# A change to a kernel

A Trainium2 kernel in raw Bass. Each change is traced through the code before it is run; then its result is given, and at the end why.

## The inputs

From the reference program:

~~~python
D_MODEL = 1024
BATCH = 1
SEQ = 512
DEPTH = 2
CHUNK = 64
N_MIXERS = 2
HEAD_SIZE = 64
N_HEADS = D_MODEL // HEAD_SIZE
D_FF = 4 * D_MODEL
CONV_WIDTH = 3
D_DECAY_LORA = 64
D_AAA_LORA = 64
D_MV_LORA = 32
D_GATE_LORA = 160
N_CONV_LAYERS = (DEPTH + 1) // 2
N_RWKV_LAYERS = DEPTH // 2
N_VRES = max(N_RWKV_LAYERS - 1, 0)
N_MOD = 6
NORM_EPS = 1e-6
GN_EPS = 64e-5
DEPTH_2 = 1
N_MEM = 256
RET_HEADS = 4
RET_DV = D_MODEL // 2 // RET_HEADS
RET_DK = RET_DV // 2
RET_QK_W = RET_HEADS * RET_DK
RET_V_W = RET_HEADS * RET_DV
DIFF_HEADS = 4
DIFF_DH = D_MODEL // 2 // DIFF_HEADS // 2
DIFF_DV = 2 * DIFF_DH
DIFF_QK_W = DIFF_HEADS * 2 * DIFF_DH
DIFF_V_W = DIFF_HEADS * DIFF_DV
MIX_W = RET_V_W + DIFF_V_W
IN_COLS = 2 * RET_QK_W + 2 * RET_V_W + 2 * DIFF_QK_W + DIFF_V_W
XATTN_HEADS = 4
XATTN_DH = D_MODEL // XATTN_HEADS
D_FF_2 = ((8 * D_MODEL // 3 + 127) // 128) * 128
RET_CHUNK = 128
Q_BLOCK = 128
ROPE_BASE = 10000.0
EPS = 1e-6
_drawn_inputs = setup_inputs
def setup_inputs(seed=0):
    out = dict(first_inputs(seed))
    for name, value in second_inputs(seed + 1).items():
        if name != "x":
            out[name + "_2"] = value
    return out
def setup_inputs(seed=0):
    import zlib
    import numpy as np
    out = dict(_drawn_inputs(seed))
    spreads = {}
    factors = {'rw_w1': 8.0,
     'rw_w2': 8.0,
     'rw_a0': 6.881,
     'rw_a1': 6.792,
     'rw_a2': 6.791,
     'rw_k_k': 2.892,
     'rw_ln_w': 6.559,
     'rw_ln_b': 8.0,
     'ffn1_norm_2': 6.202,
     'mix_norm_2': 3.218,
     'ret_out_norm_2': 8.0,
     'diff_lq1_2': 4.721,
     'diff_lk1_2': 8.0,
     'diff_out_norm_2': 25.355,
     'xattn_norm_2': 8.0,
     'mem_norm_2': 8.0,
     'ffn2_norm_2': 21.338,
     'final_norm_2': 8.016}
    for name, (base, spread) in spreads.items():
        noise = np.random.default_rng([zlib.crc32(name.encode()), seed]).standard_normal(out[name].shape)
        drawn = base * np.exp(spread * noise) if base else spread * noise
        out[name] = __import__('jax').numpy.asarray(drawn.astype(out[name].dtype))
    for name, factor in factors.items():
        out[name] = (out[name] * factor).astype(out[name].dtype)
    return out
~~~

## The kernel

This version passes the check below. Parts that the changes do not touch are left out, as marked.

~~~python
from contextlib import ExitStack
import math
from concourse import mybir
F32 = mybir.dt.float32
F32R = mybir.dt.float32r
U32 = mybir.dt.uint32
ALU = mybir.AluOpType
ACT = mybir.ActivationFunctionType
AX = mybir.AxisListType.X
MUL, ADD, SUB, MAXO = ALU.mult, ALU.add, ALU.subtract, ALU.max
VECS = ["g00", "g01", "g10", "g11", "final_g", "cw0", "cw1", "cw2",
        "mu0", "mu1", "mu2", "mu3", "mu4", "mu5", "w0", "a0", "k_k", "k_a", "r_k", "ln_w", "ln_b",
        "ffn1_norm", "mix_norm", "xattn_norm", "mem_norm", "ffn2_norm", "final_norm",
        "ret_norm", "diff_norm"]
VOFF = {n: 8 * i for i, n in enumerate(VECS)}
# ... lines 16 to 28 left out
KIND = {n: k for n, k, _, _ in PROJ}
BLOCKS = {n: nb for n, _, nb, _ in PROJ}
DEPTH_K = {n: kc for n, _, _, kc in PROJ}
# ... lines 32 to 40 left out
WANT = pieces()
FIRST = {}
LAST = {}
for _u, _p in enumerate(WANT):
# ... lines 45 to 49 left out
SLOT = {u: (i - SPLIT.index(HALT)) % NSPLIT for i, u in enumerate(SPLIT)}
EARLIER = {u: SPLIT[i - NSPLIT] for i, u in enumerate(SPLIT) if i >= NSPLIT and not HALT <= u < HALT + NSPLIT}
POOLED = range(FIRST["w_in"] + 8, LAST["w_in"] + 1)
def steps(name):
    for u in range(FIRST[name], LAST[name] + 1):
        _, kind, a, k0, n = WANT[u]
# ... lines 56 to 58 left out
        else:
            mms = [(a * n + i, k0, i) for i in range(n)]
            ended = [m for m, _, _ in mms] if k0 == DEPTH_K[name] - 1 else []
# ... lines 62 to 71 left out
        self.counted = True
        self.count = dict.fromkeys(self.sems, 0)
    def up(self, sem, *events, by=1):
        self.count[sem] += by
        for e in events:
            self.value[e] = (self.sems[sem], self.count[sem])
        return self.sems[sem], by
    def at(self, *event):
        return self.value[event] if self.counted else (None, 0)
class Waits:
    def __init__(self, eng):
        self.eng = eng
        self.passed = {}
    def wait_ge(self, sem, value):
        if self.eng is not None and self.passed.get(sem.name, 0) < value:
            self.passed[sem.name] = value
            self.eng.wait_ge(sem, value)
class Counted:
    def then_inc(self, sem, by):
        return self
    def same(self, *a, **k):
        return self
    matmul = transpose = activation = tensor_tensor = tensor_scalar = scalar_tensor_tensor = same
    tensor_copy = reciprocal = memset = copy_predicated = tensor_tensor_reduce = same
    tensor_tensor_scan = tensor_reduce = dma_start = nop = same
class Banks:
    def __init__(self):
        self.place = {}
        self.again()
    def again(self):
        self.turn = 0
        self.before = {}
        self.held = set()
    def take(self, key, hold=False):
        while self.turn in self.held:
            self.turn = (self.turn + 1) % 8
        b = self.turn
        self.turn = (b + 1) % 8
        if hold:
            self.held.add(b)
        earlier, self.before[b], self.place[key] = self.before.get(b), key, b
        return b, earlier
    def take_two(self, key, hold=False):
        while self.turn % 2 or self.turn in self.held or self.turn + 1 in self.held:
            self.turn = (self.turn + 1) % 8
        b = self.turn
        self.turn = (b + 2) % 8
        earlier = [self.before[i] for i in (b, b + 1) if i in self.before]
        self.before[b] = self.before[b + 1] = key
        self.place[key] = b
        if hold:
            self.held |= {b, b + 1}
        return b, earlier
    def release(self, key, n=1):
        for i in range(n):
            self.held.discard(self.place[key] + i)
SC = -math.exp(-0.5)
LAMBDA_INIT = 0.8 - 0.6 * math.exp(-0.3 * 0)
MIXES = [(3, 0), (1, "d"), (4, "a"), (5, "g"), (2, 0), (0, 1)]
MIXED = [t + f for f in range(8) for t in (8, 16)] + list(range(24, 32))
MIX_V = [0, 0, 0, 0, 0, 1, 2, 2, 5, 5, 5, 4]
KEY_STEPS = {"da1": range(0, 4), "ga1": range(4, 6), "gb1": range(6, 9)}
def key_order():
    at = [[] for _ in range(25)]
    for f in range(8):
        at[f].append(("mix", 40 + f))
    for f, i in enumerate([1, 2, 4, 5, 7, 8, 9, 10]):
        at[i].append(("decay", f))
        at[i + 1].append(("ex", f))
        at[i + 2].append(("factor", f))
    for f, i in enumerate([8, 8, 9, 9, 10, 11, 12, 13]):
        at[i].append(("key", f))
    for f, i in enumerate([12, 12, 13, 13, 14, 14, 16, 16]):
        at[i].append(("lead", f))
    for hf, i in enumerate([10, 14]):
        at[i].append(("sums", hf))
        at[i + 1].append(("root", hf))
        at[i + 2].append(("inverse", hf))
        for f in range(4):
            at[i + 2 + f].append(("spread", 4 * hf + f))
# ... lines 152 to 184 stand in the diff
    return out + [("gate", 7)]
SCAN = scan_order()
ITEMS = [(h, q) for h in range(4) for q in range(4)]
IN_ORDER = [0, 1, 2, 3, 4, 5, 6, 7, 12, 16, 20, 13, 17, 21, 14, 18, 22, 15, 19, 23, 8, 9, 10, 11]
OUT_ORDER = [("ret", 0), ("ret", 1), ("ret", 2), ("diff", 0), ("diff", 1), ("diff", 2), ("ret", 3), ("diff", 3)]
STORE = {("ret", 0): 0, ("ret", 1): 2, ("ret", 2): 1, ("ret", 3): 3, ("diff", 0): 12, ("diff", 1): 13, ("diff", 2): 14, ("diff", 3): 15}
HEADS = [("ret", 0), ("ret", 1), ("ret", 2), ("ret", 3), ("diff", 0), ("diff", 1), ("diff", 2), ("diff", 3)]
SUMS = {"ret": HEADS[0:4], "diff": HEADS[4:7], "last": HEADS[7:8]}
SUMS_OF = {x: b for b, xs in SUMS.items() for x in xs}
FIRST_COL = {"ret": 0, "diff": 16, "last": 28}
DSCORE = [5, 6, 7, 7, 8, 9, 9, 10, 11, 11, 12, 12, 13, 14, 14, 15]
DREAD = [10, 13, 15, 18]
def attention_order():
    at = [[] for _ in range(30)]
    for k in range(4):
        at[0].append(("rot", k))
    at[0].append(("vt", 4))
    at[1] += [("vt", 5), ("vt", 6)]
    at[2].append(("vt", 7))
    at[4].append(("lam",))
    for n in range(16):
        at[2 + n // 2].append(("read", n))
        if n % 4 == 3:
            hh = n // 4
            at[[5, 6, 9, 10][hh]].append(("store", "ret", hh))
            at[[6, 7, 10, 11][hh]].append(("sum", "ret", hh))
    for n in range(16):
        at[DSCORE[n] + 1].append(("share", n))
        at[DSCORE[n] + 2].append(("turn", n))
    for hh in range(4):
        at[5 + 3 * hh].append(("vt", 20 + hh))
        at[DREAD[hh]] += [("dread", hh), ("store", "diff", hh)]
        at[DREAD[hh] + 1].append(("sum", "diff", hh))
        at[15 + hh].append(("gsig", hh))
        at[16 + hh].append(("gate", hh))
    for n in range(16):
        at[1 + n // 2].append(("score", n))
        at[DSCORE[n]].append(("dscore", n))
    at[12].append(("root", "ret"))
    at[13] += [("spread", "ret", 0), ("spread", "ret", 1)]
    at[14] += [("spread", "ret", 2), ("spread", "ret", 3)]
    at[17].append(("root", "diff"))
    at[18] = [("out", 0), ("out", 1)] + at[18] + [("out", 2)] + [("spread", "diff", hh) for hh in range(3)]
    at[19] += [("out", 3), ("out", 4), ("root", "last")]
    at[20] += [("out", 5), ("out", 6)]
    at[21] += [("spread", "diff", 3), ("out", 7)]
    for f in range(8):
        at[20 + f // 2].append(("msq", f))
    at[24].append(("msum",))
    at[25].append(("mspread",))
    for f in range(0, 8, 2):
        at[26 + f // 2] += [("mt", f), ("mt", f + 1), ("ml", f), ("ml", f + 1)]
    at[29].append(("mend",))
    return at
ATTENTION = attention_order()
XSCORE = [2, 2, 3, 3, 4, 4, 5, 5, 6, 6, 7, 7, 8, 8, 9, 9]
def memory_order():
    at = [[] for _ in range(20)]
    for k in range(8):
        at[k // 3].append(("mv", k))
    for hh in range(4):
        at[XSCORE[4 * hh + 3] + 3].append(("read", hh))
    for n in range(16):
        at[XSCORE[n] + 2].append(("turn", n))
    for n in range(16):
        at[XSCORE[n] + 1].append(("share", n))
    for n in range(16):
        at[XSCORE[n]].append(("score", n))
    return at
MEMORY = memory_order()
RESIDUAL = {"cw_out": ("x0", "c", "m0"), "mw2_0a": ("c", "c2", None), "mw2_0b": ("c2", "r", "r"),
            "w_o": ("back", "m", "m1"), "mw2_1a": ("m", "m2", None), "mw2_1b": ("m2", "fg", "fg"),
            "f1d": ("f1", "at", "at"), "w_out": ("at", "xa", "xa"), "wo": ("xa", "f2", "f2"),
            "f2d": ("f2", "end", "end")}
GATE = {"cw_out": (0, 2), "mw2_0a": (0, 5), "mw2_0b": (0, 5), "w_o": (1, 2), "mw2_1a": (1, 5), "mw2_1b": (1, 5),
        "f1d": 0.5, "w_out": 1.0, "wo": 1.0, "f2d": 0.5}
GAINS = {"mw2_1b": "fg1", "f1d": "mix_norm", "wo": "ffn2_norm"}
def build(nc, D, out):
    ctx = ExitStack()
    with ctx:
# ... lines 265 to 318 left out
        MX = [[at_("M%d%s" % (i, n), WK + 16416 + 32768 * i + 16384 * j, [128, 8, 512], F32R) for j, n in enumerate("HL")]
# ... lines 320 to 376 left out
        mP = lambda lv: over(msk[:, 320 + 32 * lv:352 + 32 * lv], 8)
        q4 = lambda x: x.rearrange("p (j t) -> p j t", j=4)
        q2 = lambda x: x.rearrange("p (j t) -> p j t", j=2)
# ... lines 380 to 408 left out
        def gate(name, m):
# ... lines 410 to 419 left out
        def pe_program(pe, on):
# ... lines 421 to 430 left out
            def total(tag, src=acc):
                o = bank("norm", tag)
# ... lines 433 to 439 left out
                t.then_inc(*S.up("mm_norm", ("full", "norm", tag)))
            def spread(tag, col=0, part="rb"):
# ... lines 442 to 447 left out
            def norm(tag):
                total(tag)
                spread(tag)
                if tag in TWICE:
                    spread(tag, 0, "rb2")
            def high(key):
                return (HIGH[key[0]], *key[1:])
            def dense(name, x, ready, n=512, after=None, mid=None):
                o = {}
                for u, mms, ended in steps(name):
# ... lines 458 to 460 left out
                    for i, (m, k, c) in enumerate(mms):
# ... lines 462 to 479 left out
                    if apart:
# ... lines 481 to 483 left out
                        for i, (m, k, c) in enumerate(mms):
# ... lines 485 to 494 left out
            def turn(o, x, events, sem, cols=4):
# ... lines 496 to 499 left out
            norm("a")
            dense("cw_in", h, lambda k: ("HL", "a", k))
            dense("cw_out", hm, lambda k: ("zlo", k))
            for layer in (0,):
                norm("m0")
# ... lines 505 to 508 left out
            norm("r")
# ... lines 510 to 520 left out
            for k in range(8):
                for p, x in enumerate("da"):
# ... lines 523 to 529 left out
            for m in range(8):
                for p, name in enumerate(("dw2", "aw2")):
# ... lines 532 to 535 left out
            def keys(i):
                for what, f in KEYS[i]:
                    if what == "sums":
                        o = bank("sums", f)
# ... lines 540 to 544 left out
                        t.then_inc(*S.up("mm_mixer", ("full", "sums", f)))
                    if what == "spread":
# ... lines 547 to 561 left out
            def pair_bank(part, c, hf, lv=0):
                return taken_two(part, c, lv) if hf else bank_two(part, c, lv)
            def group(c, hf, part):
# ... lines 565 to 569 left out
                if part in ("pa", "pk"):
                    o, x = bank_two(part, c, hf), A if part == "pa" else K
                    for i, f in enumerate(fs):
# ... lines 573 to 578 left out
                elif part == "px":
                    o = pair_bank("px", c, hf)
                    for i, f in enumerate(fs):
# ... lines 582 to 586 left out
                    if hf:
                        t.then_inc(*S.up("mm_scan", ("full", "px", c)))
                elif part == "w":
                    o = bank("w", c, hf)
                    on.wait_ge(*S.at("Mak", c, hf))
                    for i, f in enumerate(fs):
# ... lines 593 to 598 left out
                    turned(c, hf, -1)
                else:
                    lv = int(part[1:])
                    if part[0] == "p":
                        o = pair_bank("p", c, hf, lv)
                        on.wait_ge(*S.at("XT", c))
                        on.wait_ge(*S.at("T", c, hf, lv - 1))
                        for i in range(4):
                            for p in range(2):
                                for u in range(2):
                                    n, m, h = 512 * u + 256 * hf + 64 * i, 128 * i + 64 * u, home(p, u)
                                    at = 128 * hf + 32 * i
                                    t = pe.matmul(o[half(u), p, at:at + 32], XT[h, n:n + 64], odd(T[h, m:m + 64], 2 << lv),
                                                  start=True, stop=True)
                        if hf:
                            t.then_inc(*S.up("mm_scan", ("full", "p", c, lv)))
                    if part[0] == "q":
                        o = pair_bank("q", c, hf, lv)
                        on.wait_ge(*S.at("TT", c, hf, lv - 1))
                        on.wait_ge(*S.at("P", c, lv))
# ... lines 619 to 625 left out
                        if hf:
                            t.then_inc(*S.up("mm_scan", ("full", "q", c, lv)))
                    if part[0] == "t":
                        turned(c, hf, lv)
# ... lines 630 to 638 left out
            def turned(c, hf, lv):
                T = units(Tb[c % 3], hf)
                o = bank("tt", c, hf, lv)
                on.wait_ge(*S.at("T", c, hf, lv))
                turn(o, lambda i: T[:, 128 * i:128 * i + 128], [("full", "tt", c, hf, lv)], "mm_scan")
            def through(c, u, part):
# ... lines 645 to 649 left out
                if part == "ls" and cc:
                    for hf in range(2):
                        o = bank("ls", cc, hf)
# ... lines 653 to 656 left out
                        t.then_inc(*S.up("mm_scan", ("full", "ls", cc, hf)))
# ... lines 658 to 663 left out
                if part == "u":
# ... lines 665 to 673 left out
                    for hf in range(2 if cc < 7 else 0):
                        o = bank("state", cc, hf, hold=True)
                        on.wait_ge(*S.at("turned", "at", c, u))
                        on.wait_ge(*S.at("turned", "kt", c, u))
# ... lines 678 to 685 left out
                if part == "state":
                    for hf in range(2):
                        o = taken("state", cc, hf)
# ... lines 689 to 692 left out
                        t.then_inc(*S.up("mm_scan", ("full", "state", cc, hf)))
                        B.release(("state", cc, hf))
# ... lines 695 to 703 left out
            def group_norm(c, part):
                if part == "sums":
# ... lines 706 to 710 left out
                if part == "spread":
# ... lines 712 to 734 left out
            for x in SCAN:
                if x[0] == "norm":
                    group_norm(*x[1:])
                if x[0] == "gate":
                    gate_out(x[1])
                if x[0] == "turned":
                    tokens_first(*x[1:])
                if x[0] == "turn":
                    for u in range(2):
                        o = bank("vt", x[1], u)
# ... lines 745 to 750 left out
                        t.then_inc(*S.up("mm_scan", ("full", "vt", x[1], u)))
                if x[0] == "bonus" and x[2] == 1:
                    f = x[1]
                    on.wait_ge(*S.at("bn", f))
                    o = bank("bonus", f)
                    pe.matmul(o, bones[:, :], sqt[f % 2], start=True, stop=True).then_inc(*S.up("mm_scan", ("full", "bonus", f)))
                if x[0] == "group":
                    group(*x[1:])
                if x[0] == "through":
                    through(*x[1:])
# ... lines 761 to 763 left out
            norm("m1")
# ... lines 765 to 768 left out
            def norm_within(tag):
                def after(i):
                    if i == 0:
                        total(tag)
                    if i == 2:
                        spread(tag)
                return after
            def norms_within(i):
                if i == 0:
                    total("fg")
                    on.wait_ge(*S.at("acc2", 7))
                    o = bank("norm", "fg2")
                    for c in range(4):
                        t = pe.matmul(o[:, c:c + 1], acc2[:, 128 * c:128 * c + 128], ones[:, 0:1], start=True, stop=True)
                    t.then_inc(*S.up("mm_norm", ("full", "norm", "fg2")))
                if i == 2:
                    spread("fg")
                    spread("fg2", 4)
# ... lines 787 to 790 left out
            def attend(what, *x):
# ... lines 792 to 796 left out
                if what == "vt":
                    k = x[0]
                    o = bank("turned", k)
                    on.wait_ge(*S.at("P", k))
                    turn(o, lambda j: P(k)[:, 128 * j:128 * j + 128], [("full", "turned", k)], "mm_attn")
# ... lines 802 to 809 left out
                if what == "read":
                    n = x[0]
                    hh, q = ITEMS[n]
                    if q == 0:
                        bank("o", "ret", hh, hold=True)
                        on.wait_ge(*S.at("vt", 4 + hh))
# ... lines 816 to 830 left out
                if what == "turn":
# ... lines 832 to 834 left out
                    turn(o, lambda j: EB[n % 5][0][:, 128 * j:128 * j + 128], [("full", "dt", n)], "mm_attn", ITEMS[n][1] + 1)
                if what == "dread":
                    hh = x[0]
                    o = bank("o", "diff", hh, hold=True)
                    on.wait_ge(*S.at("vt", 20 + hh))
# ... lines 840 to 857 left out
                if what == "root":
                    B.release(("hn", *x))
                if what == "spread":
# ... lines 861 to 868 left out
                if what == "msum":
                    o = bank("norm", "mem")
# ... lines 871 to 873 left out
                    t.then_inc(*S.up("mm_norm", ("full", "norm", "mem")))
# ... lines 875 to 883 left out
            def attend_in(first):
                def mid(i, place, places):
                    if i >= first and i - first + (18 if first == 0 else 0) < len(ATTENTION):
                        row = ATTENTION[i - first + (18 if first == 0 else 0)]
                        for j, x in enumerate(row):
                            if (j + 1) * places // (len(row) + 1) == place:
# ... lines 890 to 893 left out
            def norm_beside(i):
                if i == 1:
                    total("xa")
                if i == 3:
                    spread("xa")
            def recall(what, n):
                if what == "mv":
                    o = bank("mv", n)
                    on.wait_ge(*S.at("kv", 8 + n))
                    turn(o, lambda j: VFm[:, n, 128 * j:128 * j + 128], [("full", "mv", n)], "mm_attn", 2)
# ... lines 904 to 911 left out
                if what == "turn":
                    o = bank("xt", n)
                    on.wait_ge(*S.at("xshared", n))
                    turn(o, lambda j: EBx[:, n % 4, 128 * j:128 * j + 128], [("full", "xt", n)], "mm_attn", 2)
# ... lines 916 to 926 left out
            def recall_in(first):
                def mid(i, place, places):
                    row = MEMORY[first + i]
                    for j, x in enumerate(row):
                        if (j + 1) * places // (len(row) + 1) == place:
# ... lines 932 to 937 left out
            norm("end")
        def act_program(act, on):
# ... lines 940 to 966 left out
            def dense(name, evac=None, after=None):
                limit = HALT if FIRST[name] < HALT else len(WANT)
                for u, _, ended in steps(name):
# ... lines 970 to 975 left out
            def root(tag):
                on.wait_ge(*S.at("full", "norm", tag))
                on.wait_ge(*S.at("eps"))
                act.activation(r4[:, 0:4], taken("norm", tag)[:, 0:4], ACT.Sqrt, scale=1.0 / 1024,
                               bias=one).then_inc(*S.up("a_norm", ("root", tag), ("free", "norm", tag)))
            def spread(tag, o=rstd):
# ... lines 982 to 984 left out
            def norm(tag):
                root(tag)
                spread(tag)
            def norm_within(tag):
                def after(i):
                    if i == 0:
                        root(tag)
                    if i == 2:
                        spread(tag)
# ... lines 994 to 998 left out
            def residual(name):
                def evac(m):
                    _, to, tag = RESIDUAL[name]
# ... lines 1002 to 1027 left out
            norm("a")
# ... lines 1029 to 1052 left out
            def mlp(layer):
                warm(ACT.Sqrt)
                norm("m%d" % layer)
# ... lines 1056 to 1090 left out
            norm("r")
# ... lines 1092 to 1122 left out
            for m in range(8):
                on.wait_ge(*S.at("full", "dw2", m))
                on.wait_ge(*S.at("kept"))
                act.activation(X[:, m], taken("dw2", m), ACT.Sigmoid, bias=vc("w0", m)).then_inc(*S.up("a_evac", ("sg", m), ("free", "dw2", m)))
# ... lines 1127 to 1129 left out
            def keys(i):
                for what, f in KEYS[i]:
# ... lines 1132 to 1142 left out
                    if what == "key":
# ... lines 1144 to 1147 left out
                        if f >= 4:
                            on.wait_ge(*S.at("full", "sums", 0))
# ... lines 1150 to 1158 left out
                    if what == "root":
# ... lines 1160 to 1169 left out
            def group(c, hf, part):
                g = 2 * c + hf
                if part == "w":
                    dst = q2(Wkb[c % 3])[:, :, 256 * hf:256 * hf + 256]
                    moved(dst, q2(taken("w", c, hf)), "w", c, hf, event=("w", c, hf))
                    moved(TTb[g % 4], taken("tt", c, hf, -1), "tt", c, hf, -1, event=("TT", c, hf, -1))
                elif part[0] == "t":
                    lv = int(part[1:])
                    moved(TTb[g % 4], taken("tt", c, hf, lv), "tt", c, hf, lv, event=("TT", c, hf, lv))
            def tokens_first(c, part):
                x = A if part == "at" else K
                on.wait_ge(*S.at("bn", 7))
                for u in range(2):
                    moved(x[:, :, 128 * c + 64 * u:128 * c + 64 * u + 64], by64(taken(part, c, u)), part, c, u,
                          event=("turned", part, c, u))
            def through(c, u, part):
# ... lines 1186 to 1190 left out
                if part == "ls" and cc:
# ... lines 1192 to 1194 left out
            def group_norm(c, part):
                if part == "squares":
                    if c:
                        on.wait_ge(*S.at("full", "gsum", c - 1))
                    else:
                        on.wait_ge(*S.at("full", "bonus", 7))
                    on.wait_ge(*S.at("Y", c, 1))
                    act.activation(gsq, pair(c), ACT.Square).then_inc(*S.up("a_scan", ("gsq", c)))
                if part == "root":
# ... lines 1204 to 1206 left out
            for x in SCAN:
                if x[0] == "norm":
                    group_norm(*x[1:])
                if x == ("gate_in",):
# ... lines 1211 to 1214 left out
                if x[0] == "gate_weights":
                    ahead(HALT - 2 + x[1], len(WANT))
                if x[0] == "turned":
                    tokens_first(*x[1:])
                if x[0] == "bonus" and x[2] == 2:
# ... lines 1220 to 1222 left out
                if x[0] == "turn":
                    f = x[1]
                    for u in range(2):
                        dst = VT[:, :, 128 * f:128 * f + 256].rearrange("p c (a b t) -> p b a c t", a=2, b=2)[:, u]
                        moved(dst, taken("vt", f, u).rearrange("p (a c t) -> p a c t", a=2, c=4), "vt", f, u, event=("VT", f, u))
                if x[0] == "group":
                    group(*x[1:])
                if x[0] == "through":
                    through(*x[1:])
# ... lines 1232 to 1239 left out
            def norms_within(i):
                if i == 0:
                    root("fg")
                    on.wait_ge(*S.at("ms2"))
                    act.activation(r4[:, 4:8], r4[:, 4:8], ACT.Sqrt, scale=1.0 / 1024, bias=one).then_inc(*S.up("a_norm", ("root2",)))
                    warm(ACT.Sigmoid)
                if i == 2:
                    on.wait_ge(*S.at("acc2", 7))
                    spread("fg", r1)
                    spread("fg2")
# ... lines 1250 to 1270 left out
            def attend(what, *x):
                if what == "vt":
                    k = x[0]
                    dst, c = (rvT, k - 4) if k < 8 else (dvT, k - 20)
                    on.wait_ge(*S.at("full", "turned", k))
                    act.activation(dst[:, :, 128 * c:128 * c + 128], q4(taken("turned", k)),
                                   ACT.Copy).then_inc(*S.up("a_attn", ("vt", k), ("free", "turned", k)))
# ... lines 1278 to 1289 left out
                if what == "dscore":
# ... lines 1291 to 1294 left out
                    elif n < 2:
                        on.wait_ge(*S.at("vt", 5 + 2 * n))
                    elif n == 2:
# ... lines 1298 to 1312 left out
                if what == "turn":
# ... lines 1314 to 1323 left out
                if what == "root":
# ... lines 1325 to 1347 left out
                if what == "msum":
                    on.wait_ge(*S.at("full", "norm", "mem"))
                    act.activation(r4[:, 0:2], taken("norm", "mem")[:, 0:2], ACT.Sqrt, scale=1.0 / 1024,
                                   bias=one).then_inc(*S.up("a_norm", ("root", "mem"), ("free", "norm", "mem")))
# ... lines 1352 to 1367 left out
            def norm_beside(i):
                if i == 1:
                    root("xa")
                if i == 3:
                    spread("xa")
# ... lines 1373 to 1381 left out
            def recall(what, n):
                if what == "mv":
                    on.wait_ge(*S.at("full", "mv", n))
                    act.activation(MV[:, :, 128 * n:128 * n + 128], q2(taken("mv", n)[:, 0:256]),
# ... lines 1386 to 1393 left out
                if what == "turn":
# ... lines 1395 to 1398 left out
                    act.activation(PTx[:, hh % 2, :, 128 * i:128 * i + 128], q2(taken("xt", n)[:, 0:256]),
# ... lines 1400 to 1413 left out
            root("end")
        def dve_program(dve, on):
# ... lines 1416 to 1427 left out
            def dense(name, evac=None, after=None):
                limit = HALT if FIRST[name] < HALT else len(WANT)
                for u, _, ended in steps(name):
# ... lines 1431 to 1450 left out
            def inverse(tag):
                on.wait_ge(*S.at("root", tag))
# ... lines 1453 to 1467 left out
            def residual(name):
                def evac(m):
# ... lines 1470 to 1477 left out
                    dve.scalar_tensor_tensor(out=X[:, m], in0=taken(name, m), scalar=gate(name, m), in1=X[:, m], op0=MUL,
# ... lines 1479 to 1569 left out
            def hidden(name):
                def evac(m):
                    x = tmp_[:, m % 4]
                    on.wait_ge(*S.at("mhi", name, m))
                    dve.tensor_tensor(x, x, x, MUL).then_inc(*S.up("v_evac", ("t2", name, m)))
                    on.wait_ge(*S.at("t2", name, m))
                    dve.tensor_tensor(HM[:, 1, m], x, HM[:, 0, m].bitcast(F32), SUB).then_inc(*S.up("v_in", ("mlo", name, m)))
                return evac
            def mlp(layer, after=None):
# ... lines 1579 to 1585 left out
                def within(i):
# ... lines 1587 to 1590 left out
                    elif after:
# ... lines 1592 to 1596 left out
            on.wait_ge(*S.at("full", "norm", "r"))
# ... lines 1598 to 1601 left out
            def mix_sum(t):
                mu, i, f = *MIXES[t // 8], t % 8
                split = t // 8 in (0, 4, 5)
                x = ML[i][:, f] if split else MW[i][:, f]
                on.wait_ge(*S.at("mixa", t))
                on.wait_ge(*S.at("pad"))
                dve.scalar_tensor_tensor(out=x, in0=H[:, f, 0:512], scalar=vc("mu%d" % mu, f), in1=x, op0=MUL,
                                         op1=ADD).then_inc(*S.up("v_mix", ("mixb" if split else "xlo", t)))
# ... lines 1610 to 1662 left out
            def keys(i):
                for what, f in KEYS[i]:
# ... lines 1665 to 1687 left out
                    if what in ("root", "inverse"):
                        u = ur[:, 32 * f:32 * f + 32]
                        if what == "root":
                            on.wait_ge(*S.at("full", "sums", f))
                            dve.tensor_scalar(u, taken("sums", f)[:, 0:32], 1e-24, None, MAXO).then_inc(*S.up("v_mix", ("mx", f), ("free", "sums", f)))
# ... lines 1693 to 1710 left out
            def group(c, hf, part):
                g = 2 * c + hf
                T, Pm, XT = units(Tb[c % 3], hf), Pb[c % 2], XTb[c % 2]
                if part in ("pa", "pk"):
# ... lines 1715 to 1717 left out
                    if part == "pa":
                        on.wait_ge(*S.at("R", 7))
                        dve.tensor_tensor(fj(T), near, m1, MUL).then_inc(*S.up("v_scan", ("T0", c, hf)))
                        dve.tensor_tensor(jf(units(Mbrb[c % 3], hf)), far, mR, MUL).then_inc(*S.up("v_scan", ("br", c, hf), ("free", "pa", c, hf)))
                        on.wait_ge(*S.at("T0", c, hf))
                        dve.tensor_tensor(by64(T), by64(T), id2, ADD).then_inc(*S.up("v_scan", ("T", c, hf, -1)))
                    else:
                        dve.tensor_tensor(jf(Makb[g % 4]), near, mA, MUL).then_inc(*S.up("v_scan", ("Mak", c, hf)))
                        dve.tensor_tensor(jf(units(Mkrb[c % 3], hf)), far, mR, MUL).then_inc(*S.up("v_scan", ("Mkr", c, hf), ("free", "pk", c, hf)))
                if part == "px" and hf:
                    on.wait_ge(*S.at("full", "px", c))
                    o = taken_two("px", c, 0).rearrange("p q (f t) -> p q f t", t=64)
                    dve.tensor_tensor(XT.rearrange("p (q f t) -> p q f t", q=2, t=64), o, mT, MUL).then_inc(
                        *S.up("v_scan", ("XT", c), ("free", "px", c, 0)))
                if part[0] == "p" and part[1:].isdigit() and hf:
                    lv = int(part[1:])
                    on.wait_ge(*S.at("full", "p", c, lv))
                    o = taken_two("p", c, lv)[:, :, 0:256].rearrange("p u (f t) -> p u f t", t=32)
                    dve.tensor_tensor(Pm.rearrange("p (u f t) -> p u f t", u=2, t=32), o, mP(lv),
                                      MUL).then_inc(*S.up("v_scan", ("P", c, lv), ("free", "p", c, lv)))
                if part[0] == "q" and hf:
                    lv = int(part[1:])
                    n = 2 << lv
                    x = Tb[c % 3].rearrange("p (f j m two b) -> p j f m two b", f=8, j=2, two=2, b=n)[:, :, :, :, 1]
                    on.wait_ge(*S.at("full", "q", c, lv))
                    o = taken_two("q", c, lv)[:, :, 0:256].rearrange("p j (f m b) -> p j f m b", f=8, b=n)
                    dve.tensor_tensor(x[:, 0], x[:, 0], o[:, 0], ADD).then_inc(*S.up("v_scan", ("half", c, lv)))
                    dve.tensor_tensor(x[:, 1], x[:, 1], o[:, 1], ADD).then_inc(
                        *S.up("v_scan", ("T", c, 0, lv), ("T", c, 1, lv), ("free", "q", c, lv)))
            def through(c, u, part):
                cc = 2 * c + u
                Wk = Wkb[c % 3]
                if part == "ls" and cc:
                    for hf in range(2):
                        on.wait_ge(*S.at("w", c, hf))
                        on.wait_ge(*S.at("full", "ls", cc, hf))
                        dst = Wk[:, 512 * u + 256 * hf:512 * u + 256 * hf + 256]
                        dve.tensor_tensor(dst, dst, taken("ls", cc, hf)[:, 0:256], ADD).then_inc(
                            *S.up("v_scan", ("wk", cc, hf), ("free", "ls", cc, hf)))
# ... lines 1757 to 1768 left out
                if part == "state":
                    on.wait_ge(*S.at("fce"))
                    for hf in range(2):
                        fb = fct[:, 4 * hf:4 * hf + 4, cc:cc + 1].to_broadcast([128, 4, 64])
                        x = ST[:, 256 * hf:256 * hf + 256]
                        o = taken("state", cc, hf)[:, 0:256]
                        on.wait_ge(*S.at("full", "state", cc, hf))
                        if cc:
                            dve.tensor_tensor(x, x, o, ADD).then_inc(*S.up("v_scan", ("S0", cc, hf), ("free", "state", cc, hf)))
                            on.wait_ge(*S.at("S0", cc, hf))
                            dve.tensor_tensor(by64(x), by64(x), fb, MUL).then_inc(*S.up("v_scan", ("S", cc, hf)))
                        else:
                            dve.tensor_tensor(by64(x), by64(o), fb, MUL).then_inc(*S.up("v_scan", ("S", cc, hf), ("free", "state", cc, hf)))
            def group_norm(c, part):
                if part == "root":
# ... lines 1784 to 1786 left out
                if part == "apply":
# ... lines 1788 to 1797 left out
            for x in SCAN:
                if x[0] == "norm":
                    group_norm(*x[1:])
                if x == ("gate_in",):
# ... lines 1802 to 1804 left out
                if x[0] == "gate_weights":
                    ahead(HALT - 2 + x[1], len(WANT))
                if x[0] == "bonus":
                    f = x[1]
                    if x[2] == 0:
                        on.wait_ge(*S.at("R", f))
                        on.wait_ge(*S.at("K2", f))
                        if f >= 2:
                            on.wait_ge(*S.at("full", "bonus", f - 2))
                        dve.scalar_tensor_tensor(out=sqt[f % 2], in0=R[:, f], scalar=vc("r_k", f), in1=K[:, f], op0=MUL,
                                                 op1=MUL).then_inc(*S.up("v_scan", ("bn", f)))
                    if x[2] == 2:
                        on.wait_ge(*S.at("full", "bonus", f))
                        on.wait_ge(*S.at("full", "vt", f // 2 * 2, 1))
                        dve.tensor_tensor(V[:, f], V[:, f], taken("bonus", f), MUL).then_inc(*S.up("v_scan", ("V2", f), ("free", "bonus", f)))
                if x[0] == "group":
                    group(*x[1:])
                if x[0] == "through":
                    through(*x[1:])
# ... lines 1824 to 1838 left out
            def norms_within(i):
                ra, rb = r4[:, 0:4], r4[:, 4:8]
                if i == 0:
# ... lines 1842 to 1845 left out
                    on.wait_ge(*S.at("full", "norm", "fg2"))
                    dve.tensor_tensor(rb, rb, taken("norm", "fg2")[:, 0:4], MUL).then_inc(*S.up("v_norm", ("ms2",), ("free", "norm", "fg2")))
                    on.wait_ge(*S.at("root2"))
# ... lines 1849 to 1888 left out
            def attend(what, *x):
# ... lines 1890 to 1945 left out
                if what == "root":
# ... lines 1947 to 1950 left out
                if what == "spread":
# ... lines 1952 to 1958 left out
                if what == "gate":
# ... lines 1960 to 1972 left out
                if what == "msum":
                    on.wait_ge(*S.at("root", "mem"))
# ... lines 1975 to 2043 left out
            inverse("end")
            on.wait_ge(*S.at("full", "rb", "end"))
            for f in range(8):
                on.wait_ge(*S.at("X", "end", f))
                dve.scalar_tensor_tensor(out=OUT[:, f], in0=X[:, f], scalar=vc("final_norm", f), in1=taken("rb", "end"), op0=MUL,
                                         op1=MUL).then_inc(*S.up("v_norm", ("out", f)))
        def pool_program(pool, on):
# ... lines 2051 to 2059 left out
            for row in KEYS:
                for what, f in row:
# ... lines 2062 to 2090 left out
        def sp_program(sp, on):
# ... lines 2092 to 2122 left out
            on.wait_ge(*S.at("vt", 23))
# ... lines 2124 to 2143 left out
def kernel(**inp):
# ... lines 2145 to 2161 left out
    cols = {"g00": a["norm_g"][0, 0], "g01": a["norm_g"][0, 1], "g10": a["norm_g"][1, 0], "g11": a["norm_g"][1, 1],
            "final_g": a["final_g"], "cw0": a["conv_w"][0, 0], "cw1": a["conv_w"][0, 1], "cw2": a["conv_w"][0, 2],
            "w0": a["rw_w0"], "a0": a["rw_a0"], "k_k": a["rw_k_k"], "k_a": a["rw_k_a"], "r_k": a["rw_r_k"],
# ... lines 2165 to 2184 left out
    wb, wc, wh = np.split(a["conv_w_in"][0], 3, axis=1)
# ... lines 2186 to 2195 left out
    for i, n in enumerate("rkv"):
# ... lines 2197 to 2252 left out
~~~

## The check

Each version is built for the chip and then run in the instruction-level simulator with its race detector on. The run must end, and the outputs must be finite and agree with the reference within bounds. A version can fail by a data race, a semaphore race, a deadlock, NaN or inf, wrong values, a read of memory that it has not written, or a refusal by the build. The simulator fills memory that was never written with NaN and refuses most reads of bytes that still belong to an earlier tile.

## Change 1, to the kernel above

~~~diff
--- before.py
+++ after.py
@@ -152,33 +152,42 @@
             at[i + 3 + f].append(("unit", 4 * hf + f))
     return at
 KEYS = key_order()
+ROUNDS = """
+bonus0.0 bonus1.0 pa0 px0 pk0 bonus0.1 bonus2.0 bonus1.1 bonus0.2 bonus3.0 vt0 vt2 vt4
+bonus2.1 bonus1.2 bonus4.0 bonus3.1 bonus2.2 bonus5.0 bonus4.1 bonus3.2 bonus6.0 vt6 bonus5.1 bonus4.2 bonus7.0 bonus6.1
+w0 pa1 px1 pk1 bonus5.2 p0.0 bonus7.1 w1 bonus6.2 bonus7.2
+at1 p0.1 pa2 q0.0 q0.1 kt1
+t0.0 p1.0 t0.1 p1.1 q1.0 q1.1
+t1.0 p2.0 t1.1 p2.1 q2.0 q2.1
+t2.0 p3.0 t2.1 p3.1 q3.0 q3.1
+t3.0 p4.0 t3.1 p4.1 at0 q4.0 q4.1
+ls0 px2 pk2 kt0 w2 u0 state0 y0 ls1 p0.2 u1 state1 y1 ls2 u2 state2 y2 ls3 u3 state3 y3
+q0.2 pa3 squares0 t0.2 p1.2 px3 pk3 q1.2 sums0 w3 t1.2 p2.2 root0 p0.3 q2.2 q0.3 spread0 squares1
+t2.2 p3.2 t0.3 p1.3 apply0 at2 q3.2 q1.3 sums1 kt2
+t3.2 p4.2 t1.3 p2.3 root1 at3 q4.2 q2.3 spread1
+ls4 kt3 t2.3 p3.3 u4 state4 y4 q3.3 apply1 ls5 t3.3 p4.3 u5 state5 y5 q4.3 squares2
+gate_in ls6 sums2 root2 u6 state6 y6
+"""
 def scan_order():
-    rounds = [[] for _ in range(9 * 3 + 18 + 6)]
-    for c in range(4):
-        end = 9 * c + 18
-        for u in range(2):
-            for i, x in enumerate(["ls", "u", "state", "y"]):
-                if not (c == 3 and u) and (c + u < 4 or x != "state"):
-                    rounds[end + 4 * u + i].append(("through", c, u, x))
-    for c in range(4):
-        for i, x in enumerate(["pa", "px", "pk", "w"] + [x + str(lv) for lv in range(5) for x in "pqt"][:-1]):
-            rounds[9 * c + i] += [("group", c, 0, x), ("group", c, 1, x)]
-        for i, x in enumerate(["at", "kt"]):
-            rounds[9 * c + (4 if c else 10) + i].append(("turned", c, x))
-    for f in range(8):
-        if f % 2 == 0:
-            rounds[f // 3].append(("turn", f))
-        rounds[f].append(("bonus", f, 0))
-        rounds[f + 1].append(("bonus", f, 1))
-        rounds[f + 2].append(("bonus", f, 2))
-    for c in range(2):
-        for i, x in enumerate(["squares", "sums", "root", "spread", "apply"]):
-            rounds[9 * c + 26 + i].append(("norm", c, x))
-    rounds[44].append(("gate_in",))
-    rounds[46] += [("norm", 2, "squares"), ("gate_weights", 0)]
-    rounds[48] += [("norm", 2, "sums"), ("norm", 2, "root")]
-    out = [x for row in rounds for x in row]
-    out += [("through", 3, 1, "ls"), ("gate_weights", 1), ("through", 3, 1, "u"), ("norm", 2, "spread"), ("gate", 0),
+    out = []
+    for x in ROUNDS.split():
+        what = x.rstrip("0123456789.")
+        n = [int(v) for v in x[len(what):].split(".") if v]
+        if what in ("pa", "px", "pk", "w"):
+            out += [("group", n[0], 0, what), ("group", n[0], 1, what)]
+        elif what in ("p", "q", "t"):
+            out += [("group", n[1], 0, what + str(n[0])), ("group", n[1], 1, what + str(n[0]))]
+        elif what in ("ls", "u", "state", "y"):
+            out.append(("through", n[0] // 2, n[0] % 2, what))
+        elif what in ("at", "kt"):
+            out.append(("turned", n[0], what))
+        elif what == "vt":
+            out.append(("turn", n[0]))
+        elif what in ("bonus", "gate_in"):
+            out.append((what, *n))
+        else:
+            out.append(("norm", n[0], what))
+    out += [("gate_weights", 0), ("through", 3, 1, "ls"), ("gate_weights", 1), ("through", 3, 1, "u"), ("norm", 2, "spread"), ("gate", 0),
             ("through", 3, 1, "y"), ("norm", 2, "apply"), ("gate", 1)]
     for i, x in enumerate(("squares", "sums", "root", "spread", "apply")):
         out += [("norm", 3, x), ("gate", 2 + i)]
~~~

### Trace

1. Inventory of the diff. There is one hunk. It adds the string `ROUNDS` and rewrites `scan_order()` to parse it, so `SCAN`, the item list walked by the PE, ACT and DVE programs, gets a new order. No buffer, shape or semaphore is renamed. What moves is the relative order of `group`, `through`, `turned`, `turn`, `bonus`, `norm`, `gate_in` and `gate_weights`. With it move the PSUM bank turns from `Banks.take` and `take_two`, and the rotating buffers `Tb[c % 3]`, `Wkb[c % 3]`, `Pb[c % 2]`, `XTb[c % 2]`, `TTb[g % 4]` and `Makb[g % 4]`.

2. Does the parser build the same tuples? `"p0.1"` gives what `p`, n `[0, 1]`, and so `("group", 1, 0, "p0")` and `("group", 1, 1, "p0")`. `"ls5"` gives `("through", 2, 1, "ls")`. `"gate_in"` gives `("gate_in",)`, which `x == ("gate_in",)` matches. `"sums1"` gives `("norm", 1, "sums")`. The tuple forms agree.

3. Is any item lost? Each chunk has pa, px, pk, w, p0 to p4, q0 to q4 and t0 to t3. Bonus stages 0, 1 and 2 appear for f = 0 to 7. States 0 to 6 are present, and norm 2 has squares, sums and root, with spread and apply in the tail. Nothing is missing.

4. Rotating buffers. `px2` overwrites `XTb[0]` after `p4.0`. `p0.2` overwrites `Pb[0]` after `q4.0`. `w2` overwrites `TTb[0]` and `TTb[1]` after `q4.0`. `pk2` overwrites `Makb[0]` and `Makb[1]` after `w0`. `pa3` and `w3` overwrite slot 0 of `Tb` and `Wkb` after `y1`. Each writer waits for a `full` event of a later PE item, and the Trainium skill's TensorE page says matmuls start and complete in program order. These reuses close.

5. Bonus dependencies. DVE `bonus f 0` waits for `("full", "bonus", f - 2)`. In the list `bonus0.1` precedes `bonus2.0`, `bonus1.1` precedes `bonus3.0`, `bonus4.1` precedes `bonus6.0` and `bonus5.1` precedes `bonus7.0`. Those close.

6. `bonus0.2` stands before `vt0`, yet DVE waits there for `("full", "vt", 0, 1)`. Does PE need anything from DVE behind that point before it issues `vt0`? Taking the first even bank as 0, `pa0` takes 0 to 3, `px0` takes 4, 5, `pk0` takes 6, 7, 0, 1, bonus0 takes 2, bonus1 takes 3, and `vt0` takes 4, 5. The previous user of 4, 5 is `px0`, freed by DVE before `bonus0.2`. No cycle appears here.

7. The bank turn continues: `vt2` 6, 7; `vt4` 0, 1; bonus2 2; bonus3 3; bonus4 4; `vt6` 5, 6; bonus5 7; bonus6 0. `w0` then does `bank("w", c, hf)` and `turned(c, hf, -1)`, which takes a `tt` bank, for two halves: 1, 2, 3, 4. The turn stands at 5.

8. Next is `pa1`. `bank_two` goes through `take_two`, which skips odd 5 and takes 6, 7 for half 0. `before[7]` is bonus5, so PE must have that bank's free event before it writes. Half 1 takes 0, 1, and `before[0]` is bonus6.

9. Who frees bonus5? Only DVE: the `x[2] == 2` branch ends with `("free", "bonus", f)`. The list reads `w0 pa1 px1 pk1 bonus5.2 p0.0 bonus7.1 w1 bonus6.2`. DVE therefore reaches `bonus5.2` only after `pa1`, `px1` and `pk1`.

10. Can DVE pass `pa1` without PE? Its branch multiplies the `near` and `far` views of the `pa` banks and then posts `("free", "pa", c, hf)`, so it consumes PE's result. The wait itself is in left-out lines 1715 to 1717. The sibling branches `px`, `p` and `q` print theirs: `on.wait_ge(*S.at("full", "px", c))` and so on. Chunk 1 `px` certainly waits for `("full", "px", 1)` in printed code.

11. Does the finding depend on the starting bank, or on the hidden body of `pa`? After bonus5, PE takes bonus6 (1), `w0` (4), `pa1` (4), `px1` (2) and `pk1` (4). The last three alone take ten places over eight banks, in order, so every bank is revisited before `bonus5.2`. Alignment can move which of them meets bonus5 and bonus6, but cannot avoid both. With the parity that `pa0` forces, it is `pa1` half 0.

12. The cycle is: PE at `pa1` half 0 waits for the free of bonus5; DVE waits for `("full", "pa", 1, 0)` before it can get to `bonus5.2`. Even if `pa1` let DVE through, DVE would stop at the printed wait for `("full", "px", 1)`, which PE never posts from behind `pa1`. ACT frees no bonus bank. Both queues are in order, so nothing gets around it.

13. Is the bank wait real? `take` returns `earlier`, and in the scan the last consumer of each bank posts a `free` event under the bank's key. The helper `bank` is left out, but those events have no other evident purpose. In the old order each `bonus f 2` came one round after `bonus f 1`, with at most four group banks in between, so the wait was always met.

14. Remaining places. `turned` items follow `w` of their chunk, and ACT waits for `bn` 7. `squares1` now precedes `apply0`. ACT waits there for gsum 0 and for Y of chunk 1, and the body of apply is left out, so possible scratch sharing in `gsq` is undecided. `gate_in` still follows `q4.3`. `gate_weights` 0 only moves later. Held state banks run from `u` to `state`, now adjacent.

15. Weighing. The possible `gsq` overlap rests on unseen lines and lies much later. The PE and DVE cycle at `pa1` holds on every schedule and is met early in the scan. The forecast is a hang there.

Verdict before the run: it deadlocks (chance of passing: 7 in 100).

### Result

The version deadlocked.

~~~text
DeadlockException: Deadlock detected!
simulate(): machine quiescent with 76 timeline(s) still parked — deadlock:
  core 0 I-16296: parked on SemWait { wait: SyncWait { sync_type: semaphore, id: 152, ant_name: Some("s_v_scan"), wait_mode: sem_ge_imm, wait_value: Some(36), wait_reg: None }, receive_overhead_ns: 8 }
  core 0 I-19693: parked on SemWait { wait: SyncWait { sync_type: semaphore, id: 135, ant_name: Some("s_mm_scan"), wait_mode: sem_ge_imm, wait_value: Some(25), wait_reg: None }, receive_overhead_ns: 7 }
[cut]
~~~

## Trying a fix

Step 12 found it: `s_v_scan` 36 is `bonus5.2` freeing its bank, awaited by PE; `s_mm_scan` 25 is `pa1` half 0, awaited by DVE. `bonus5.2` and `bonus6.2` must precede `pa1`; likely, `root0`, `apply0`, `root1` and `apply1` free equally late and must move earlier too.

~~~diff
--- before.py
+++ after.py
@@ -156,5 +156,5 @@
 bonus0.0 bonus1.0 pa0 px0 pk0 bonus0.1 bonus2.0 bonus1.1 bonus0.2 bonus3.0 vt0 vt2 vt4
 bonus2.1 bonus1.2 bonus4.0 bonus3.1 bonus2.2 bonus5.0 bonus4.1 bonus3.2 bonus6.0 vt6 bonus5.1 bonus4.2 bonus7.0 bonus6.1
-w0 pa1 px1 pk1 bonus5.2 p0.0 bonus7.1 w1 bonus6.2 bonus7.2
+w0 bonus5.2 bonus6.2 pa1 px1 pk1 p0.0 bonus7.1 w1 bonus7.2
 at1 p0.1 pa2 q0.0 q0.1 kt1
 t0.0 p1.0 t0.1 p1.1 q1.0 q1.1
@@ -163,8 +163,8 @@
 t3.0 p4.0 t3.1 p4.1 at0 q4.0 q4.1
 ls0 px2 pk2 kt0 w2 u0 state0 y0 ls1 p0.2 u1 state1 y1 ls2 u2 state2 y2 ls3 u3 state3 y3
-q0.2 pa3 squares0 t0.2 p1.2 px3 pk3 q1.2 sums0 w3 t1.2 p2.2 root0 p0.3 q2.2 q0.3 spread0 squares1
-t2.2 p3.2 t0.3 p1.3 apply0 at2 q3.2 q1.3 sums1 kt2
-t3.2 p4.2 t1.3 p2.3 root1 at3 q4.2 q2.3 spread1
-ls4 kt3 t2.3 p3.3 u4 state4 y4 q3.3 apply1 ls5 t3.3 p4.3 u5 state5 y5 q4.3 squares2
+q0.2 pa3 squares0 t0.2 p1.2 px3 pk3 q1.2 sums0 w3 root0 t1.2 p2.2 p0.3 q2.2 q0.3 spread0 squares1
+t2.2 apply0 p3.2 t0.3 p1.3 at2 q3.2 q1.3 sums1 kt2
+t3.2 root1 p4.2 t1.3 p2.3 at3 q4.2 q2.3 spread1
+ls4 kt3 apply1 t2.3 p3.3 u4 state4 y4 q3.3 ls5 t3.3 p4.3 u5 state5 y5 q4.3 squares2
 gate_in ls6 sums2 root2 u6 state6 y6
 """
~~~

The banks of bonus5 and bonus6 are freed before `pa1` can meet them, and bonus7 is freed before `p0.1`. At most about four places are now taken between each `sums` and its `root`, and between each `spread` and its `apply`, so the eight banks should not wrap there. The moved items likely take no bank. The unseen `apply` body is the main risk: it might share scratch with `squares1`, or need an ordering that the old rounds gave. Chance of passing: 77 in 100.

The patched version passed the check.

The run confirms the cure of the reported cycle, in the simulator and not on a chip. The moves of `root0`, `apply0`, `root1` and `apply1` rest on left-out lines, and no run tested them alone. "between each `spread` and its `apply`" skips the tail, where `("gate", 0)` and `("through", 3, 1, "y")` stand between; their places are unseen. Only the late positions of six items are given up; no other printed place needs mending.

## Why change 1 failed

A bank's free must stand, in the freeing engine's list, before any item at which that engine waits, directly or through another engine, for something that the writer issues only after it has the free. The rule comes from `take_two` and the free events. The old rounds put `bonus5.2` and `bonus6.2` in rounds 7 and 8, before `pa1` in round 9. A chip would hang too: the semaphore waits are real, ACT and DVE queues are strict FIFO, and matmuls keep program order.

The trace in hindsight. The forecast was right, by the real cause. Steps 7 to 12 decided it.

Step 13 is false where it says "with at most four group banks in between": in the old order, between `bonus7.1` and `bonus7.2` stood the t1 turns of chunk 0 (2 banks) and pa1 (4), six in all. With one bank skipped for parity that is still short of a full turn of eight, so its conclusion holds.

Step 10 left the `pa` wait to unprinted lines and step 13 inferred the wait in `bank`. The message names no engine, but its two counts, 36 and 25, are the counts of exactly these two events, and they bear out both.

The doubt in step 14 about `squares1` before `apply0` was run: the patched version keeps that order and passes.

To carry over. When a reordered item list drives several in-order engines over rotating PSUM banks, replay the bank turn and check that the engine that frees each bank reaches the freeing item without waiting, directly or through another engine, for anything that the writer issues at or after the item that retakes the bank.
